# A change to a kernel

A Trainium2 kernel in Tile. Each change is traced through the code before it is run; then its result is given, and at the end why.

## The inputs

From the reference program:

~~~python
D_MODEL = 1024
BATCH = 1
SEQ = 1024
DEPTH = 1
SSM_WIDTH = D_MODEL // 2
SSM_GROUP = 16
SSM_GROUPS = SSM_WIDTH // SSM_GROUP
SSM_STATE = 64
DT_MIN = 0.001
DT_MAX = 0.1
HEAD_DIM = 64
HEADS_PER_GROUP = 4
ATTN_PATTERNS = ((128, 1), (512, 4), (2048, 16))
N_HEADS = HEADS_PER_GROUP * len(ATTN_PATTERNS)
ATTN_WIDTH = N_HEADS * HEAD_DIM
ATTN_OUT_WIDTH = HEADS_PER_GROUP * HEAD_DIM
ROPE_THETA = 10000.0
N_BRANCHES = 2
IN_WIDTH = SSM_WIDTH + 3 * ATTN_WIDTH + N_BRANCHES * D_MODEL
D_FF = -(-8 * D_MODEL // (3 * 256)) * 256
CONV_WIDTH = 3
LN_EPS = 1e-5
NEG_INF = -1e30
DEEPNORM_ALPHA = (2 * DEPTH) ** 0.25
DEEPNORM_BETA = (8 * DEPTH) ** -0.25
kernel_name = "hybrid_s5_dilated_attn_convffn_deepnorm"
~~~

The reference program's inputs, by name, type and shape:

~~~text
x: float32 [1, 1024, 1024]
positions: int32 [1, 1024]
w_in: float32 [1, 1024, 4864]
b_in: float32 [1, 4864]
ssm_lam_re: float32 [1, 2, 32, 64]
ssm_lam_im: float32 [1, 2, 32, 64]
ssm_log_dt: float32 [1, 2, 32]
ssm_b_re: float32 [1, 2, 32, 64, 16]
ssm_b_im: float32 [1, 2, 32, 64, 16]
ssm_c_re: float32 [1, 2, 32, 16, 64]
ssm_c_im: float32 [1, 2, 32, 16, 64]
ssm_d: float32 [1, 512]
w_glu_v: float32 [1, 512, 1024]
w_glu_g: float32 [1, 512, 1024]
w_attn_br: float32 [1, 256, 1024]
w_out: float32 [1, 1024, 1024]
ln1_g: float32 [1, 1024]
ln1_b: float32 [1, 1024]
w_up: float32 [1, 1024, 5632]
conv_w: float32 [1, 3, 5632]
conv_b: float32 [1, 5632]
w_down: float32 [1, 2816, 1024]
ln2_g: float32 [1, 1024]
ln2_b: float32 [1, 1024]
~~~

## The kernel

This version passes the check below. Parts that the changes do not touch are left out, as marked.

~~~python
import math
from contextlib import ExitStack
import numpy as np
import concourse.bass as bass
from concourse import mybir
F32 = mybir.dt.float32
F32R = mybir.dt.float32r
I32 = mybir.dt.int32
AF = mybir.ActivationFunctionType
ALU = mybir.AluOpType
PSUM = bass.MemoryType.PSUM
DRAM = bass.MemoryType.DRAM
P = 128
S = 1024
D = 1024
KT = 8
NG = 32
NST = 64
NCH = 16
SSMW = 512
HD = 64
NFF = 22
ALPHA = 2.0 ** 0.25
EPS = 1e-5
RMAGIC = 12582912.0
NEG = -1e30
TCK = {"schedule_with_timeline_sim": True}
DILS = (1, 4, 16)
LAG = 3
GATES0 = 8
KEEP = 5
def _parts(value, bits, n):
    out, rest = [], value
    for _ in range(n - 1):
        e = math.floor(math.log2(abs(rest))) - bits + 1
        p = math.floor(rest / 2.0 ** e) * 2.0 ** e
        out.append(p)
        rest -= p
    out.append(float(np.float32(rest)))
    return out
PI_PARTS = _parts(math.pi, 8, 4)
TWO_PI_PARTS = [2.0 * p for p in PI_PARTS]
INV_PI = float(np.float32(1.0 / math.pi))
INV_2PI = float(np.float32(0.5 / math.pi))
TWO_PI_DN = float(np.nextafter(np.float32(2.0 * math.pi), np.float32(0)))
if TWO_PI_DN * 0.5 > math.pi:
    TWO_PI_DN = float(np.nextafter(np.float32(TWO_PI_DN), np.float32(0)))
PI_DN = float(np.nextafter(np.float32(math.pi), np.float32(0)))
_OUTS = [((S, D), "float32")]
# ... lines 50 to 67 left out
def prepare(inp):
# ... lines 69 to 77 left out
    def ftiles(m):
        n = m.shape[1] // P
        return c(m.reshape(-1, P, n, P).transpose(2, 1, 0, 3).reshape(n, P, -1))
    o["wq"] = ftiles(w[:, 512:1280])
    o["wk"] = ftiles(w[:, 1280:2048])
# ... lines 83 to 89 left out
    o["lam"] = c(np.tile(np.concatenate(lam, axis=1), (2, 1)))
# ... lines 91 to 107 left out
class K:
    def __init__(self, tc, A, out, dbg=None):
        self.tc, self.nc, self.A, self.out, self.dbg = tc, tc.nc, A, out, dbg or {}
        self.pinned = False
    def pool(self, name, bufs, space=bass.MemoryType.SB, side=None):
        return self.tc.tile_pool(name=name, bufs=bufs, space=space, side=side, reuse_waits="tile")
    def tt(self, out, a, b, op, eng=None):
        (eng or self.nc.vector).tensor_tensor(out, a, b, op)
    def ts(self, out, a, s1, op0, s2=None, op1=None, eng=None):
        e = eng or self.nc.vector
        if op1 is None:
            e.tensor_scalar(out, a, s1, None, op0)
        else:
            e.tensor_scalar(out, a, s1, s2, op0, op1)
    def stt(self, out, a, s, b, op0, op1):
        self.nc.vector.scalar_tensor_tensor(out, a, s, b, op0, op1)
    def act(self, out, a, f, **kw):
        self.nc.scalar.activation(out, a, f, **kw)
    def split(self, raw, hi, lo, lo_eng):
        self.act(hi, raw, AF.Copy)
        lo_eng.tensor_tensor(lo, raw, hi.bitcast(F32), ALU.subtract)
    def load_w(self, src, eng=None, keep=None):
        nc, r = self.nc, self.ring
        raw = r.tile([P, 1024], F32, tag="raw", name="raw")
        nc.sync.dma_start(raw, src)
        if keep:
            self.n_kept = getattr(self, "n_kept", 0) + 1
        hi, lo = ((keep.tile([P, 1024], F32R, name=f"w{t}{self.n_kept}") if keep else r.tile([P, 1024], F32R, tag=t, name=f"w{t}"))
                  for t in ("hi", "lo"))
        self.split(raw, hi, lo, eng or nc.gpsimd)
        return hi, lo
    def mm(self, *args, **kw):
        self.pin(self.nc.tensor.matmul(*args, **kw))
    def transpose(self, out, a):
        self.pin(self.nc.tensor.transpose(out, a, self.ident))
    def pin(self, ins):
        if self.pinned:
            self.tc.keep_in_program_order(ins)
    def mm3_steps(self, ps, terms):
        n = len(terms)
        for i, (ah, al, bh, bl) in enumerate(terms):
            self.mm(ps, ah, bh, start=(i == 0), stop=False)
            yield
            self.mm(ps, ah, bl, start=False, stop=False)
            yield
            self.mm(ps, al, bh, start=False, stop=(i == n - 1))
            yield
    def mm3(self, ps, terms):
        for _ in self.mm3_steps(ps, terms):
            pass
    def rint(self, out, a):
        self.ts(out, a, RMAGIC, ALU.add, RMAGIC, ALU.subtract)
    def run(self, upto="all"):
        tc, nc, A = self.tc, self.nc, self.A
        with ExitStack() as ctx:
            cst = ctx.enter_context(self.pool("cst", 1))
            self.ring = ctx.enter_context(self.pool("ring", 3))
            dram = ctx.enter_context(tc.tile_pool(name="dram", bufs=1, space=DRAM))
            self.gd = [dram.tile([P, S], F32, name=f"gd{i}") for i in range(16)]
            self.qkd = [dram.tile([192, S], F32, name=f"qkd{i}") for i in range(12)]
            self.csd = [dram.tile([P, 256], F32, name=f"csd{i}") for i in range(3)]
            self.vd = [dram.tile([S, 256], F32, name=f"vd{i}") for i in range(3)]
            self.zd = [dram.tile([P, 1024], F32, name=f"zd{i}") for i in range(4)]
            self.hd = [dram.tile([P, D], F32, name=f"hd{i}") for i in range(8)]
            self.kd = [dram.tile([P, 240], F32, name=f"kd{i}") for i in range(8)]
            self.atd = [dram.tile([S, 264], F32, name=f"atd{i}") for i in range(2)]
            cbig = cst.tile([P, 320 + 3 * P], F32, name="cbig")
            self.csm = csm = cst.tile([P, 8], F32, name="csm")
# ... lines 176 to 183 left out
            with ExitStack() as cx:
# ... lines 185 to 188 left out
                for k in range(KT):
                    self.xh.append(xp.tile([P, S], F32R, name=f"xh{k}"))
                    self.xl.append(xp.tile([P, S], F32R, name=f"xl{k}"))
# ... lines 192 to 195 left out
                        self.feature_tile(A["wk"][2 * gi + pr], self.bq[:, 6 + 2 * gi + pr:7 + 2 * gi + pr], self.qkd[6 + 2 * gi + pr])
# ... lines 197 to 202 left out
                def gates():
                    for i in range(GATES0, 16):
                        yield from self.feature_steps(A["wg"][i], self.bg[:, i:i + 1], self.gd[i], i == 15)
                self.attention_phase(atp, gates(), (16 - GATES0) * 48)
            mp = right.enter_context(self.pool("mp", 1, side="right"))
            self.mh = mp.tile([P, KT, S], F32R, name="mh")
            self.ml = mp.tile([P, KT, S], F32R, name="ml")
# ... lines 210 to 212 left out
    def feature_tile(self, *args):
        for _ in self.feature_steps(*args):
            pass
    def feature_steps(self, src, bias, dst, last=False):
# ... lines 217 to 219 left out
        cols = [slice(512 * h, 512 * h + 512) for h in range(2)]
        pss = [self.psg.tile([P, 512], F32, tag="a", name="psg") for _ in range(2)]
# ... lines 222 to 229 left out
        for h in range(2):
            c, ps = cols[h], pss[h]
            yield from steps[h]
            o = self.gsb.tile([P, 512], F32, tag="g", name="gout")
# ... lines 234 to 241 left out
    def v_tiles(self, gi):
# ... lines 243 to 245 left out
        for i in range(0, 8, 2):
            o = self.gsb.tile([P, 2, 256], F32, tag="g", name="vout")
            ps = self.psg.tile([P, 2, 256], F32, tag="a", name="psv")
            for e in range(2):
                c = slice(P * (i + e), P * (i + e) + P)
                self.mm3(ps[:, e], [(self.xh[k][:, c], self.xl[k][:, c], wv[k // 4][0][:, k % 4], wv[k // 4][1][:, k % 4])
                                    for k in range(KT)])
            self.tt(o, ps, self.bv[:, 256 * gi:256 * gi + 256].unsqueeze(1).to_broadcast([P, 2, 256]), ALU.add)
            nc.sync.dma_start(self.vd[gi][P * i:P * i + 2 * P, :].rearrange("(e p) f -> p e f", e=2), o)
    def ssm_phase(self, cs, bp):
        tc, nc, A = self.tc, self.nc, self.A
        co = cs.enter_context(self.pool("co", 1))
        self.utm = co.tile([P, NG, 8, NCH], F32, name="utm")
        wts = {}
        with self.pool("xraw", 1) as xr:
            raws = []
            for q in range(2):
                rw = xr.tile([P, 1024], F32, name=f"rawu{q}")
                raws.append(rw)
                for a in range(4):
                    kt = 4 * q + a
                    c = slice(256 * a, 256 * a + 256)
                    nc.sync.dma_start(rw[:, c], A["wu"][0, q][:, c])
                    rx = xr.tile([P, S], F32, name=f"rawx{kt}")
                    raws.append(rx)
                    if kt == 0:
                        for h in range(2):
                            cc = slice(512 * h, 512 * h + 512)
                            nc.sync.dma_start(rx[:, cc], A["xT"][kt][:, cc])
                    else:
                        nc.sync.dma_start(rx, A["xT"][kt])
            bud = co.tile([P, 2, SSMW], F32, name="bud")
            lam = co.tile([P, 2, 64], F32, name="lam")
            ldt = co.tile([P, 64], F32, name="ldt")
# ... lines 280 to 282 left out
            for q in range(2):
                hi = self.ring.tile([P, 1024], F32R, tag="hi", name="uhi")
                lo = self.ring.tile([P, 1024], F32R, tag="lo", name="ulo")
                wts[0, q] = hi, lo
                for a in range(4):
                    kt = 4 * q + a
                    c = slice(256 * a, 256 * a + 256)
                    nc.vector.tensor_copy(hi[:, c], raws[5 * q][:, c])
                    self.tt(lo[:, c], raws[5 * q][:, c], hi[:, c].bitcast(F32), ALU.subtract)
                    for h in range(2 if kt == 0 else 1):
                        cc = slice(512 * h, 512 * h + 512) if kt == 0 else slice(0, S)
                        self.split(raws[5 * q + 1 + a][:, cc], self.xh[kt][:, cc], self.xl[kt][:, cc], nc.vector)
        nc.sync.dma_start(self.cbig, A["cbig"])
# ... lines 296 to 298 left out
        bqg = bp.tile([P, 28], F32, name="bqg")
        self.bq, self.bg = bqg[:, 0:12], bqg[:, 12:28]
        self.bv = bp.tile([P, 768], F32, name="bvt")
# ... lines 302 to 304 left out
        with self.pool("psu", 4, space=PSUM) as psu:
            def evac(s2, half, ps):
                c = slice(256 * half, 256 * half + 256)
                for j in range(2):
                    self.tt(self.utm[:, 16 * half:16 * half + 16, 2 * s2 + j], ps[:, j].rearrange("p (g c) -> p g c", c=NCH),
                            bub[:, c].rearrange("p (g c) -> p g c", c=NCH), ALU.add)
            def lhs(t, kt, s):
                return t[kt][:, 7 - s::8]
            ps = [psu.tile([P, 2, 256], F32, tag="u", name=f"psu{i}") for i in range(4)]
            for kt in range(8):
                wh, wl = (t.rearrange("p (a n) -> p a n", a=4)[:, kt % 4] for t in wts[0, kt // 4])
                for s in range(8):
                    o = ps[s // 2][:, s % 2]
                    a, b = lhs(self.xh, kt, s), lhs(self.xl, kt, s)
                    st = kt == 0 and s % 2 == 0
                    nc.tensor.matmul(o, a, wh, start=st, stop=False, skip_group_check=True)
                    nc.tensor.matmul(o, a, wl, start=False, stop=False, skip_group_check=True)
# ... lines 322 to 324 left out
            for q in range(2):
                wts[1, q] = self.load_w(A["wu"][1, q])
            for s2 in range(4):
                pt = psu.tile([P, 2, 256], F32, tag="u", name="psu_b")
                for j in range(2):
                    terms = []
                    for kt in range(8):
                        wh, wl = (t.rearrange("p (a n) -> p a n", a=4)[:, kt % 4] for t in wts[1, kt // 4])
                        s = 2 * s2 + j
                        terms.append((lhs(self.xh, kt, s), lhs(self.xl, kt, s), wh, wl))
# ... lines 335 to 341 left out
        for cb in range(4):
            z = self.late.tile([P, 8, P], F32, tag="z", name="z", bufs=1)
# ... lines 344 to 347 left out
            for h in range(2):
                zt = self.late.tile([P, 4, P], F32, tag="zt", name="zt", bufs=1)
                pt = pst.tile([P, 4, P], F32, tag="t", name="psz")
# ... lines 351 to 354 left out
    def coefficients(self, co, lre, lim, ldt):
        ts, tt, stt = self.ts, self.tt, self.stt
        nc = self.nc
        n_ = [0]
        def t(shape=(P, 64), dt=F32):
            n_[0] += 1
            return self.tmp.tile(list(shape), dt, tag=f"c{n_[0]}", name=f"c{n_[0]}")
        self.tmpx = self.pool("ctmp", 1, side="right")
        self.tmp = self.tmpx.__enter__()
        def exp_parts(x0, lo, hi, need_e, need_m1):
            x, n, r, p, em = t(), t(), t(), t(), t()
            ts(x, x0, lo, ALU.max, hi, ALU.min)
            ts(n, x, 1.4426950408889634, ALU.mult)
            self.rint(n, n)
            stt(r, n, -0.693359375, x, ALU.mult, ALU.add)
            stt(r, n, 2.12194440e-4, r, ALU.mult, ALU.add)
            ts(p, r, 1.0 / 362880.0, ALU.mult)
            for k in (40320.0, 5040.0, 720.0, 120.0, 24.0, 6.0):
                stt(p, p, 1.0 / k, r, ALU.add, ALU.mult)
            stt(p, p, 0.5, r, ALU.add, ALU.mult)
            tt(em, p, r, ALU.mult)
            tt(em, em, r, ALU.add)
            n1, s1, s2 = t(), t(), t()
            ii = t(dt=I32)
            ts(n1, n, -126.0, ALU.max, 127.0, ALU.min)
            tt(n, n, n1, ALU.subtract)
            ts(n, n, -126.0, ALU.max, 127.0, ALU.min)
            for src, dst in ((n1, s1), (n, s2)):
                ts(dst, src, 127.0, ALU.add, 8388608.0, ALU.mult)
                nc.vector.tensor_copy(ii, dst)
                nc.vector.tensor_copy(dst, ii.bitcast(F32))
            e = m1 = None
            if need_e:
                e = t()
                stt(e, em, 1.0, s1, ALU.add, ALU.mult)
                tt(e, e, s2, ALU.mult)
            if need_m1:
# ... lines 392 to 406 left out
        self.rho = co.tile([P, 64], F32, name="rho")
        nc.vector.tensor_copy(self.rho, e8)
        n, r, r2, e, d = t(), t(), t(), t(), t()
        ts(n, y, INV_PI, ALU.mult)
        self.rint(n, n)
        stt(r, n, -PI_PARTS[0], y, ALU.mult, ALU.add)
        stt(r, n, -PI_PARTS[1], r, ALU.mult, ALU.add)
        rl = t()
        nc.vector.memset(rl, 0.0)
# ... lines 416 to 430 left out
        for k in (13, 11, 9, 7, 5, 3):
            sg = 1.0 if (k // 2) % 2 == 0 else -1.0
            stt(sn, sn, sg / f(k), r2, ALU.add, ALU.mult)
        stt(sn, sn, 1.0, r, ALU.add, ALU.mult)
        ts(cn, r2, 1.0 / f(16), ALU.mult)
        for k in (14, 12, 10, 8, 6, 4, 2):
            sg = 1.0 if (k // 2) % 2 == 0 else -1.0
            stt(cn, cn, sg / f(k), r2, ALU.add, ALU.mult)
        ts(cn, cn, 1.0, ALU.add)
        s2, cx, am1, ar, ai = t(), t(), t(), t(), t()
        stt(s2, sn, 2.0, sn, ALU.mult, ALU.mult)
        ts(cx, s2, -1.0, ALU.mult, 1.0, ALU.add)
        tt(am1, em1, cx, ALU.mult)
        tt(am1, am1, s2, ALU.subtract)
        ts(ar, am1, 1.0, ALU.add)
        stt(ai, sn, 2.0, cn, ALU.mult, ALU.mult)
        tt(ai, ai, ex, ALU.mult)
        den, kr, ki, q = t(), t(), t(), t()
# ... lines 449 to 460 left out
        self.fh = fh = co.tile([P, 64], F32, name="fh")
        self.fl = fl = co.tile([P, 64], F32, name="fl")
        ts(fh, r, INV_PI, ALU.mult)
        ts(fh, fh, 192.0, ALU.add, 192.0, ALU.subtract)
        for part in PI_PARTS:
            stt(r, fh, -part, r, ALU.mult, ALU.add)
        tt(r, r, rl, ALU.add)
        ts(fl, r, INV_PI, ALU.mult)
        for z in (fh, fl):
            ts(z[:, 32:64], z[:, 32:64], -1.0, ALU.mult)
        self.pk = [co.tile([P, 8, 64], F32, name=f"pk{i}") for i in range(2)]
        self.pq = [co.tile([P, 9, 64], F32, name=f"pq{i}") for i in range(2)]
        up, dn = slice(0, 64), slice(64, 128)
        a0, b0 = self.pk[0][:, 0], self.pk[1][:, 0]
        nc.vector.tensor_copy(a0[up], kr[up])
# ... lines 476 to 490 left out
        self.rotary_tables(t)
        self.tmpx.__exit__(None, None, None)
    def rotary_tables(self, t):
        nc, ts = self.nc, self.ts
# ... lines 495 to 502 left out
        for part in TWO_PI_PARTS:
            self.stt(an, nn, -part, an, ALU.mult, ALU.add)
        ts(an, an, PI_DN, ALU.min, -PI_DN, ALU.max)
        for i, z in ((1, -1.0), (2, 1.0)):
            sn = t(q)
# ... lines 508 to 513 left out
    def ssm_u8(self, b, blk, pst, dsk):
        nc = self.nc
        pt = pst.tile([P, 4, P], F32, tag="t", name="psu8")
        for g in range(4):
            nc.tensor.transpose(pt[:, g], self.utm[:, 4 * b + g].rearrange("p s c -> p (s c)"), self.ident)
        u8 = self.late.tile([P, 4, P], F32, tag="u8", name="u8")
        self.act(u8, pt, AF.Copy)
        du = self.late.tile([P, 4, 8, NCH], F32, tag="du", name="du")
        dv = dsk[:, 64 * b:64 * b + 64].rearrange("p (g c) -> p g c", g=4).unsqueeze(2).to_broadcast([P, 4, 8, NCH])
        nc.gpsimd.tensor_tensor(du, self.utm[:, 4 * b:4 * b + 4], dv, ALU.mult)
        return u8, du
    def ssm_block(self, b, blk, pst, pss, psy, u8, du, zv):
        nc, tt, ts = self.nc, self.tt, self.ts
        gp = nc.gpsimd
        up, dn = slice(0, 64), slice(64, 128)
        sgn = self.csm[:, 2:3]
        bc = blk.tile([P, 4, 2, 4, NCH], F32, tag="bc", name="bc")
        for h in range(2):
            nc.scalar.dma_start(bc[64 * h:64 * h + 64].rearrange("p a d g c -> p (a d g c)"), self.A["bc"][b])
        X, CA, XB = {}, {}, {}
        for d in range(2):
            c0 = 32 * d + 4 * b
            cols = slice(c0, c0 + 4)
            def outer(pw, vec, m, rev):
                v = pw[:, ::-1] if rev else pw
                v = v[:, 0:m, cols].rearrange("p l g -> p g l").unsqueeze(3)
                w = bc[:, vec, d].unsqueeze(2)
                return v.to_broadcast([P, 4, m, NCH]), w.to_broadcast([P, 4, m, NCH])
            for which, m, pw, v1, v2 in ((0, 8, self.pk, 0, 1), (1, 9, self.pq, 2, 3)):
                o = (self.late if which else blk).tile([P, 4, m, NCH], F32, tag=f"X{which}{d}", name=f"X{which}{d}", bufs=1 + which)
                q = blk.tile([P, 4, 9, NCH], F32, tag="Xq", name="Xq", bufs=1)[:, :, 0:m]
# ... lines 545 to 554 left out
            xb = blk.tile([P, 4, 2, NCH], F32, tag=f"XB{d}", name=f"XB{d}", bufs=1)
# ... lines 556 to 558 left out
        pk = pst.tile([P, 4, P], F32, tag="t", name="psk")
# ... lines 560 to 564 left out
        kp = blk.tile([P, 240], F32, tag="kp", name="kp", bufs=1)
# ... lines 566 to 569 left out
        M = self.late.tile([P, 4, P], F32, tag="M", name="M")
# ... lines 571 to 574 left out
        for d in range(2):
            pt = pst.tile([P, 4, P], F32, tag="t", name="pst")
            for g in range(4):
                nc.tensor.transpose(pt[:, g], X[d][:, g].rearrange("p a c -> p (a c)"), self.ident)
            win[d] = blk.tile([P, 4, P], F32, tag=f"win{d}", name=f"win{d}", bufs=1)
            self.act(win[d], pt, AF.Copy)
        st = {}
        for d in range(2):
            c0 = 32 * d + 4 * b
            k8 = self.k8.unsqueeze(1).to_broadcast([P, 4, P])
            fh = self.fh[:, c0:c0 + 4].unsqueeze(2).to_broadcast([P, 4, P])
            fl = self.fl[:, c0:c0 + 4].unsqueeze(2).to_broadcast([P, 4, P])
            th = blk.tile([P, 4, P], F32, tag="th", name="th", bufs=1)
            t2 = blk.tile([P, 4, P], F32, tag="t2", name="t2", bufs=1)
            SS = blk.tile([P, 4, P], F32, tag="SS", name="SS")
# ... lines 590 to 597 left out
            CC = blk.tile([P, 4, P], F32, tag="CC", name="CC")
# ... lines 599 to 601 left out
            ps = pss.tile([P, 4, P], F32, tag="s", name="pss")
            for g in range(4):
                nc.tensor.matmul(ps[:, g], win[d][:, g], u8[:, g], start=True, stop=True)
            w1 = blk.tile([P, 4, P], F32, tag="w1", name="w1")
            w2 = blk.tile([P, 4, P], F32, tag="w2", name="w2")
# ... lines 607 to 611 left out
            for g in range(4):
                rho = self.rho[:, c0 + g:c0 + g + 1].to_broadcast([P, P])
                v = slice(None, None, -1) if d else slice(None)
                nc.vector.tensor_tensor_scan(w[:, g, v], rho, w1[:, g, v], 0.0, ALU.mult, ALU.add)
            tt(w2[up], w[dn], SS[dn], ALU.mult)
            tt(w2[dn], w[up], SS[up], ALU.mult)
            (nc.vector if b == 7 else gp).tensor_tensor(w1, w1, CC, ALU.mult)
            sr = self.late.tile([P, 4, P + 2], F32, tag=f"sr{d}", name=f"sr{d}", bufs=1)
# ... lines 620 to 623 left out
        py = psy.tile([P, 4, P], F32, tag="y", name="psy")
# ... lines 625 to 632 left out
    def attention_phase(self, atp, filler, n_filler):
        tc, nc, A, tt = self.tc, self.nc, self.A, self.tt
        gp = nc.gpsimd
        self.at = atp.tile([P, 2, S], F32, name="at")
        with ExitStack() as cx:
            ac = cx.enter_context(self.pool("ac", 1))
            rp = cx.enter_context(self.pool("rp", 6))
            qp = cx.enter_context(self.pool("qp", 2))
            wk = cx.enter_context(self.pool("awk", 2))
            w3 = cx.enter_context(self.pool("aw3", 3))
            pss = cx.enter_context(self.pool("psS", 2, space=PSUM))
            psp = cx.enter_context(self.pool("psP", 2, space=PSUM))
            pso = cx.enter_context(self.pool("psO", 2, space=PSUM))
            COS = ac.tile([P, S], F32, name="cos")
            SIN = ac.tile([P, S], F32, name="sin")
# ... lines 648 to 651 left out
            def prepare_group(gi):
                d = min(DILS[gi], 8)
                ns = S // d
                roped = {}
                for which, off in (("k", 6), ("q", 0)):
                    ro = qp.tile([P, 2, S], F32, tag=which, name=which)
                    for pr in range(2):
                        src = self.qkd[off + 2 * gi + pr]
                        src = src.rearrange("(h r) t -> h r t", h=2)
                        for z in range(2):
                            c = slice(512 * z, 512 * z + 512)
                            qb = rp.tile([P, 512], F32, tag="qb", name="qb")
                            nc.sync.dma_start(qb, src[:, 0:64, c])
                            qs = rp.tile([P, 512], F32, tag="qb", name="qs")
# ... lines 666 to 672 left out
                vt = qp.tile([P, 9, 256], F32, tag="v", name="v")
# ... lines 674 to 688 left out
            for t in range(n_units + 5):
                if t < n_units:
                    gi, i, u = 2 - t // 16, t % 16 // 2, t % 2
                    if t % 16 == 6 and gi > 0:
                        with tc.issue_after(self.rope_load):
                            groups[gi - 1] = prepare_group(gi - 1)
                    if u == 0:
                        st = w3.tile([P, 264], F32, tag="st", name="st")
                        po = pso.tile([P, 4, HD], F32, tag="o", name="pso")
                    parts[t] = self.attend(gi, i, u, groups[gi], st, po, wk, w3, pss, psp)
                for b in (t, t - 1, t - 2, t - 4):
                    if b in parts and next(parts[b], "end") == "end":
                        del parts[b]
                while done < (t + 1) * n_filler // (n_units + 4) and next(filler, "end") != "end":
                    done += 1
            for _ in filler:
                pass
            self.pinned = False
    def attend(self, gi, i, u, group, st, po, wk, w3, pss, psp):
# ... lines 708 to 711 left out
        if d == 1:
            lo, hi = max(0, q0 - 64), min(S, q0 + 192)
            m0 = 64 + lo - (q0 - 64)
            mask = self.band[:, m0:m0 + hi - lo]
# ... lines 716 to 730 left out
        n = hi - lo
        r = slice(64 * u, 64 * u + 64)
        ps = pss.tile([P, 2, 256], F32, tag="S", name="psS")
        for e in range(2):
            self.mm(ps[:, e, 0:n], q[r, e, q0:q0 + P], k[r, e, lo:hi], start=True, stop=True,
                             skip_group_check=True)
        sm = wk.tile([P, 2, 256], F32, tag="sm", name="sm", bufs=3)
        nm = w3.tile([P, 2], F32, tag="nm", name="nm")
# ... lines 739 to 748 left out
        pp = psp.tile([P, 2, 2, P], F32, tag="p", name="psp")
        pt = w3.tile([P, 2, 2, P], F32, tag="pt", name="pt")
        for e in range(2):
            for ci, (c0, cn, _) in enumerate(chunks):
                self.transpose(pp[0:cn, ci, e], sm[:, e, c0:c0 + cn])
        ranges = ([(slice(0, len(chunks)), chunks[0][1])] if len({cn for _, cn, _ in chunks}) == 1 else
                  [(slice(ci, ci + 1), cn) for ci, (_, cn, _) in enumerate(chunks)])
        for cs, cn in ranges:
            if u == 0:
# ... lines 758 to 761 left out
        for e in range(2):
            h = u + 2 * e
            for ci, (c0, cn, vi) in enumerate(chunks):
                self.mm(po[:, h], pt[0:cn, ci, e], vt[0:cn, vi, HD * h:HD * h + HD],
                                 start=(ci == 0), stop=(ci == len(chunks) - 1), skip_group_check=True)
        if u == 0:
            return
        if d != 1:
            self.act(st[:, 0:256], po.rearrange("p h e -> p (h e)"), AF.Copy)
            dst = self.atd[gi - 1]
            if d == 4:
# ... lines 773 to 777 left out
        else:
            acc = self.combine(i, st, po, wk, w3)
            yield
            self.attention_out(i, acc, psp)
    def combine(self, i, st, po, wk, w3):
        nc, tt = self.nc, self.tt
        scale = HD ** -0.5
        og = wk.tile([P, 2, 264], F32, tag="og", name="og", bufs=1)
        for g in range(2):
            nc.sync.dma_start(og[:, g], self.atd[g][P * i:P * i + P, :])
        mx = w3.tile([P, 4], F32, tag="mx", name="mx")
        tt(mx, st[:, 256:260], og[:, 0, 256:260], ALU.max)
        tt(mx, mx, og[:, 1, 256:260], ALU.max)
        e = w3.tile([P, 3, 4], F32, tag="e", name="e")
        dn = w3.tile([P, 3, 4], F32, tag="dn", name="dn")
# ... lines 793 to 803 left out
        acc = wk.tile([P, 4, HD], F32, tag="acc", name="acc", bufs=1)
        t2 = wk.tile([P, 4, HD], F32, tag="acc2", name="acc2", bufs=1)
        def w(g):
            return e[:, g].unsqueeze(2).to_broadcast([P, 4, HD])
        tt(acc, po, w(0), ALU.mult)
        for g in (1, 2):
            tt(t2, src[g][:, 0:256].rearrange("p (h e) -> p h e", h=4), w(g), ALU.mult)
            tt(acc, acc, t2, ALU.add)
        return acc
    def attention_out(self, i, acc, psp):
        ps = psp.tile([P, 512], F32, tag="p", name="psat")
        for j in range(2):
            self.transpose(ps[:, P * j:P * j + P], acc[:, 2 * j:2 * j + 2].rearrange("p h e -> p (h e)"))
        c = slice(P * i, P * i + P)
        v = ps[:, 0:256].rearrange("p (j t) -> p j t", j=2)
        self.act(self.at[:, :, c], v, AF.Copy)
    def layer_norm(self, r, g, b, wk, done, cols=(slice(0, 512), slice(512, 1024))):
        nc = self.nc
        st = wk.tile([P, 4, 6], F32, tag="bst", name="bst")
        n = len(cols)
        for h, c in enumerate(cols):
            nc.vector.bn_stats(st[:, h], r[:, c])
        mv = wk.tile([P, 2], F32, tag="mv", name="mv")
        nc.vector.bn_aggr(mv, st[:, 0:n])
        sd = wk.tile([P, 1], F32, tag="sd", name="sd")
        self.act(sd, mv[:, 1:2], AF.Sqrt, bias=self.csm[:, 5:6])
        nc.vector.reciprocal(sd, sd)
        for h in range(2):
            c = slice(512 * h, 512 * h + 512)
            self.stt(r[:, c], r[:, c], mv[:, 0:1], g[:, c], ALU.subtract, ALU.mult)
            self.stt(r[:, c], r[:, c], sd, b[:, c], ALU.mult, ALU.add)
            done(h, c)
    def mix_phase(self):
        nc, A, tt = self.nc, self.A, self.tt
        with ExitStack() as cx:
# ... lines 839 to 841 left out
            zp = cx.enter_context(self.pool("zp", 2))
            wk = cx.enter_context(self.pool("gwk", 2))
            pa = cx.enter_context(self.pool("pa", 3, space=PSUM, side="right"))
            zh, zl = [], []
            for cb in range(4):
                zh.append(zt.tile([P, S], F32R, name=f"zh{cb}"))
                zl.append(zt.tile([P, S], F32R, name=f"zl{cb}"))
            ath = zt.tile([P, 2, S], F32R, name="ath")
            atl = zt.tile([P, 2, S], F32R, name="atl")
            first = self.load_w(A["wglu"][0])
            zi = []
            for cb in range(4):
                zi.append((zp if cb % 2 == 0 else self.ring).tile([P, S], F32, tag="zi" if cb % 2 == 0 else "raw", name="zi"))
                nc.sync.dma_start(zi[cb], self.zd[cb])
            for h in range(2):
                for cb in range(4):
# ... lines 858 to 861 left out
                    else:
                        self.act(a, v, AF.Copy)
                    tt(b, v, a.bitcast(F32), ALU.subtract, nc.gpsimd if cb % 2 else None)
            sp, ab = {}, {}
            def glu(j):
                wh, wl = first if j == 0 else self.load_w(A["wglu"][j])
                wh, wl = (t.rearrange("p (k f) -> p k f", k=8) for t in (wh, wl))
                for h in range(2):
                    c = slice(512 * h, 512 * h + 512)
                    sg = wk.tile([P, 512], F32, tag="sg", name="sg", bufs=3)
                    nc.sync.dma_start(sg, self.gd[j][:, c])
                    self.act(sg, sg, AF.Sigmoid)
                    ps = {}
                    for m in (1, 0):
                        ps[m] = self.psg.tile([P, 512], F32, tag="a", name=f"psv{m}")
                        self.mm3(ps[m], [(wh[:, 4 * m + k], wl[:, 4 * m + k], zh[k][:, c], zl[k][:, c]) for k in range(4)])
                    gg = wk.tile([P, 512], F32, tag="gg", name="gg")
                    self.act(gg, ps[1], AF.Sigmoid)
                    tt(gg, ps[0], gg, ALU.mult)
                    sp[j, h] = spp.tile([P, 512], F32, tag="sp", name="sp")
                    nc.gpsimd.tensor_tensor(sp[j, h], gg, sg, ALU.mult)
            def mix(j):
                if j % 4 == 0:
                    raw = self.ring.tile([P, 1024], F32, tag="raw", name="abr")
                    nc.sync.dma_start(raw, A["wab"][j // 4])
                    ah = abp.tile([P, 4, 2, P], F32R, name="abh")
                    al = abp.tile([P, 4, 2, P], F32R, name="abl")
                    self.split(raw, ah.rearrange("p a b f -> p (a b f)"), al.rearrange("p a b f -> p (a b f)"), nc.gpsimd)
                    ab[0] = ah, al
                if j == 0:
                    for h in range(2):
                        c = slice(512 * h, 512 * h + 512)
                        self.split(self.at[:, :, c], ath[:, :, c], atl[:, :, c], nc.vector)
                ah, al = ab[0]
                for h in range(2):
                    c = slice(512 * h, 512 * h + 512)
                    ga = wk.tile([P, 512], F32, tag="ga", name="ga", bufs=3)
                    nc.sync.dma_start(ga, self.gd[8 + j][:, c])
                    self.act(ga, ga, AF.Sigmoid)
                    pb = pa.tile([P, 512], F32, tag="a", name="psab")
                    self.mm3(pb, [(ah[:, j % 4, k], al[:, j % 4, k], ath[:, k, c], atl[:, k, c]) for k in range(2)])
                    tt(ga, pb, ga, ALU.mult)
                    nc.gpsimd.tensor_tensor(ga, ga, sp[j, h], ALU.add)
                    self.split(ga, self.mh[:, j, c], self.ml[:, j, c], nc.vector)
            for j in range(KT + LAG):
                if j < KT:
                    glu(j)
                if j >= LAG:
                    mix(j - LAG)
    def ffn(self, right):
        tc, nc, A, tt = self.tc, self.nc, self.A, self.tt
        mh, ml = self.mh, self.ml
        with ExitStack() as ch:
            chh = ExitStack()
            hp = chh.enter_context(self.pool("hp", 1))
            hh = hp.tile([P, KT, S], F32R, name="hh")
            hl = hp.tile([P, KT, S], F32R, name="hl")
            with ExitStack() as cx:
                wk = cx.enter_context(self.pool("owk", 4))
                lw = cx.enter_context(self.pool("lw", 1))
                pt = cx.enter_context(self.pool("ptr", 2, space=PSUM))
                po = [cx.enter_context(self.pool(f"po{z}", 1, space=PSUM)) for z in range(6)]
                bank = {0: 0, 1: 2, 2: 4, 3: 0, 4: 2, 5: 4, 6: 0, 7: 2}
                gb = lw.tile([P, 2, D], F32, name="lngb")
                for z in range(2):
                    nc.sync.dma_start(gb[:, z], A["ln"][z:z + 1].partition_broadcast(P))
                for tiles in ((0, 1, 2), (3, 4, 5), (6, 7)):
                    ps = {(i, n): po[bank[i] + n].tile([P, 512], F32, tag="o", name="pso") for i in tiles for n in range(2)}
                    w = {}
                    for k, i in self.order(KT, tiles):
                        if k not in w:
                            w[k] = self.load_w(A["wo"][k], nc.vector if k % 4 == 3 else None)
                        self.mm_rows(ps, i, k, KT, mh[:, k, P * i:P * i + P], ml[:, k, P * i:P * i + P], w[k])
                    for i in tiles:
                        r = wk.tile([P, D], F32, tag="r", name="r")
                        nc.sync.dma_start(r, A["x"][P * i:P * i + P, :])
                        for n in range(2):
                            c = slice(512 * n, 512 * n + 512)
                            self.stt(r[:, c], r[:, c], ALPHA, ps[i, n], ALU.mult, ALU.add)
                        def transposed(q, c):
                            nc.sync.dma_start(self.hd[i][:, c], r[:, c])
                            tr = pt.tile([P, 4, P], F32, tag="t", name="ptr")
                            for j in range(4):
                                k = 4 * q + j
                                nc.tensor.transpose(tr[:, j], r[:, P * k:P * k + P], self.ident)
                            v = [m[:, 4 * q:4 * q + 4, P * i:P * i + P] for m in (hh, hl)]
                            self.act(v[0], tr, AF.Copy)
                            tt(v[1], tr, v[0].bitcast(F32), ALU.subtract)
                        self.layer_norm(r, gb[:, 0], gb[:, 1], wk, transposed)
            right.close()
            gp_ = ch.enter_context(self.pool("gpool", 1, side="right"))
            G = gp_.tile([P, NFF, S], F32, name="G")
            with ExitStack() as cu:
                wk = cu.enter_context(self.pool("uwk", 2))
                cwp = cu.enter_context(self.pool("cwp", 1))
                pu = [cu.enter_context(self.pool(f"pu{z}", 1, space=PSUM)) for z in range(4)]
                cw = cwp.tile([P, NFF * 8], F32, name="cwt")
                nc.scalar.dma_start(cw, A["cw"])
                for j in range(NFF):
                    ws, ps, cv = [], [], []
                    for m in range(2):
                        wh, wl = self.load_w(A["wup"][j, m])
                        ws.append([t.rearrange("p (k f) -> p k f", k=KT) for t in (wh, wl)])
                        ps.append(pu[(3, 1, 2, 0)[(2 * j + m) % 4]].tile([P, S], F32, tag="u", name="psup"))
                    for h in range(2):
                        c = slice(512 * h, 512 * h + 512)
                        for m in range(2):
                            wh, wl = ws[m]
                            self.mm3(ps[m][:, c], [(wh[:, k], wl[:, k], hh[:, k, c], hl[:, k, c]) for k in range(KT)])
                    for m in range(2):
                        w0 = 8 * j + 4 * m
                        y = wk.tile([P, S], F32, tag=f"cv{m}", name="cv")
                        self.act(y, ps[m], AF.Identity, scale=cw[:, w0 + 1:w0 + 2], bias=cw[:, w0 + 3:w0 + 4])
                        self.stt(y[:, 1:S], ps[m][:, 0:S - 1], cw[:, w0:w0 + 1], y[:, 1:S], ALU.mult, ALU.add)
                        self.stt(y[:, 0:S - 1], ps[m][:, 1:S], cw[:, w0 + 2:w0 + 3], y[:, 0:S - 1], ALU.mult, ALU.add)
                        cv.append(y)
                    self.act(cv[0], cv[0], AF.Gelu)
                    tt(G[:, j], cv[0], cv[1], ALU.mult)
            chh.close()
            with ExitStack() as cd:
                wk = cd.enter_context(self.pool("dwk", 2))
                lw = cd.enter_context(self.pool("lw2", 1))
                po = [cd.enter_context(self.pool(f"po{z}", 1, space=PSUM)) for z in range(8)]
                gb = lw.tile([P, 2, D], F32, name="lngb2")
                for z in range(2):
                    nc.sync.dma_start(gb[:, z], A["ln"][2 + z:3 + z].partition_broadcast(P))
                bank = {0: 0, 1: 6, 2: 2, 3: 4, 4: 0, 5: 6, 6: 2, 7: 4}
                kept = {}
                for tiles in ((0, 1, 2), (3, 4, 5), (6, 7)):
                    ps = {(i, n): po[bank[i] + n].tile([P, 512], F32, tag="o", name="pso2") for i in tiles for n in range(2)}
                    wd = P * len(tiles)
                    t0 = P * tiles[0]
                    w = {}
                    def operands(k):
                        if k in w:
                            return w[k]
                        if k < NFF - KEEP:
                            wts = self.load_w(A["wd"][k], nc.vector if len(tiles) == 2 and k % 3 == 2 else None)
                        else:
                            if k not in kept:
                                kept[k] = self.load_w(A["wd"][k], None, lw)
                            wts = kept[k]
                        if k == 0 and t0 == 0:
                            a = self.ring.tile([P, 384], F32R, tag="hi", name="ghi0")
                            b = self.ring.tile([P, 384], F32R, tag="lo", name="glo0")
                        else:
                            a = wk.tile([P, 384], F32R, tag="ghi", name="ghi", bufs=KEEP + 1)
                            b = wk.tile([P, 384], F32R, tag="glo", name="glo", bufs=KEEP + 1)
                        self.split(G[:, k, t0:t0 + wd], a[:, 0:wd], b[:, 0:wd], nc.vector)
                        w[k] = wts, a, b
                        return w[k]
                    def rows(i, k, cols=(slice(0, 512), slice(512, 1024))):
                        wts, a, b = operands(k)
                        c = slice(P * (i - tiles[0]), P * (i - tiles[0]) + P)
                        self.mm_rows(ps, i, k, NFF, a[:, c], b[:, c], wts, cols)
                    end = range(NFF - KEEP, NFF)
                    for k, i in self.order(NFF - KEEP, tiles, KEEP):
                        rows(i, k)
                    for i in tiles:
                        cut = (0, 512, 768, 1024) if i == 7 else (0, 512, 1024)
                        cols = [slice(c0, c1) for c0, c1 in zip(cut, cut[1:])]
                        if i == 7:
                            for c in cols:
                                for k in end:
                                    rows(i, k, (c,))
                        else:
                            for k in end:
                                rows(i, k)
                        r = wk.tile([P, D], F32, tag="r2", name="r2")
                        nc.sync.dma_start(r, self.hd[i])
                        for c in cols:
                            self.stt(r[:, c], r[:, c], ALPHA, ps[i, c.start // 512][:, c.start % 512:(c.stop - 1) % 512 + 1], ALU.mult, ALU.add)
                        def store(h, c):
                            nc.sync.dma_start(self.out[P * i:P * i + P, c], r[:, c])
                        self.layer_norm(r, gb[:, 0], gb[:, 1], wk, store, cols)
    @staticmethod
    def order(n, tiles, after=0):
        for k0 in range(0, n, 2):
            ks = range(k0, min(k0 + 2, n))
            if k0 == 0 or (k0 + 2 >= n and not after):
                yield from ((k, i) for i in tiles for k in ks)
            else:
                yield from ((k, i) for k in ks for i in tiles)
    def mm_rows(self, ps, i, k, n, ah, al, w, cols=(slice(0, 512), slice(512, 1024))):
        mm = self.nc.tensor.matmul
        for c in cols:
            o = ps[i, c.start // 512][:, c.start % 512:(c.stop - 1) % 512 + 1]
            mm(o, ah, w[0][:, c], start=(k == 0), stop=False, skip_group_check=True)
            mm(o, ah, w[1][:, c], start=False, stop=False, skip_group_check=True)
            mm(o, al, w[0][:, c], start=False, stop=(k == n - 1), skip_group_check=True)
def kernel(**inputs):
    import concourse.bacc as bacc
    import concourse.tile as tile
    from concourse.bass_utils import run_bass_kernel_spmd
    arrays = prepare(inputs)
    nc = bacc.Bacc("TRN2", target_bir_lowering=False, num_devices=1)
    A = {n: nc.dram_tensor(n, a.shape, mybir.dt.from_np(a.dtype), kind="ExternalInput").ap() for n, a in arrays.items()}
    shape, dtype = _OUTS[0]
    out = nc.dram_tensor("out_0_dram", shape, mybir.dt.from_np(np.dtype(dtype)), kind="ExternalOutput").ap()
# ... lines 1061 to 1065 left out
~~~

## The check

Each version is built for the chip and then run in the instruction-level simulator with its race detector on. The run must end, and the outputs must be finite and agree with the reference within bounds. A version can fail by a data race, a semaphore race, a deadlock, NaN or inf, wrong values, a read of memory that it has not written, or a refusal by the build. The simulator fills memory that was never written with NaN and refuses most reads of bytes that still belong to an earlier tile. Tile gives a tile its slot at its first write; tiles of one tag take their slots in the order in which the code first writes them, while other ready work may be reordered; a deadlock over slots is found when the kernel is built.

## Change 1, to the kernel above

~~~diff
--- before.py
+++ after.py
@@ -991,16 +991,19 @@
                     ps = {(i, n): po[bank[i] + n].tile([P, 512], F32, tag="o", name="pso2") for i in tiles for n in range(2)}
                     wd = P * len(tiles)
                     t0 = P * tiles[0]
-                    w = {}
+                    w, wts = {}, {}
                     def operands(k):
                         if k in w:
                             return w[k]
-                        if k < NFF - KEEP:
-                            wts = self.load_w(A["wd"][k], nc.vector if len(tiles) == 2 and k % 3 == 2 else None)
-                        else:
-                            if k not in kept:
-                                kept[k] = self.load_w(A["wd"][k], None, lw)
-                            wts = kept[k]
+                        for z in range(k, min(k + 3, NFF)):
+                            if z in wts:
+                                continue
+                            if z < NFF - KEEP:
+                                wts[z] = self.load_w(A["wd"][z], nc.vector if len(tiles) == 2 and z % 3 == 2 else None)
+                            else:
+                                if z not in kept:
+                                    kept[z] = self.load_w(A["wd"][z], None, lw)
+                                wts[z] = kept[z]
                         if k == 0 and t0 == 0:
                             a = self.ring.tile([P, 384], F32R, tag="hi", name="ghi0")
                             b = self.ring.tile([P, 384], F32R, tag="lo", name="glo0")
@@ -1008,12 +1011,12 @@
                             a = wk.tile([P, 384], F32R, tag="ghi", name="ghi", bufs=KEEP + 1)
                             b = wk.tile([P, 384], F32R, tag="glo", name="glo", bufs=KEEP + 1)
                         self.split(G[:, k, t0:t0 + wd], a[:, 0:wd], b[:, 0:wd], nc.vector)
-                        w[k] = wts, a, b
+                        w[k] = wts[k], a, b
                         return w[k]
                     def rows(i, k, cols=(slice(0, 512), slice(512, 1024))):
-                        wts, a, b = operands(k)
+                        wk_, a, b = operands(k)
                         c = slice(P * (i - tiles[0]), P * (i - tiles[0]) + P)
-                        self.mm_rows(ps, i, k, NFF, a[:, c], b[:, c], wts, cols)
+                        self.mm_rows(ps, i, k, NFF, a[:, c], b[:, c], wk_, cols)
                     end = range(NFF - KEEP, NFF)
                     for k, i in self.order(NFF - KEEP, tiles, KEEP):
                         rows(i, k)
~~~

### Trace

1. The hunks, in order.
- Hunk 1a: `w = {}` becomes `w, wts = {}, {}`. This gives each tile group a fresh dict `wts` beside `w`.
- Hunk 1b: in `operands(k)` the load of row k becomes a loop `for z in range(k, min(k + 3, NFF))`, which loads rows k, k+1 and k+2 where they are missing. It touches ring tags "raw", "hi" and "lo", and the kept tiles in `lw`.
- Hunk 2a: `w[k] = wts, a, b` becomes `w[k] = wts[k], a, b`.
- Hunk 2b: `rows` unpacks into `wk_` instead of `wts`, and passes `wk_` to `mm_rows`. No PSUM bank, shape or index of a matmul changes.

2. Names. Does any assignment inside `operands` make `wts` local and so unbound? The body only does `wts[z] = ...`, which is an item store, so `wts` resolves to the dict of the enclosing loop body. `rows` no longer assigns `wts`. `wk_` does not hide the pool `wk`, which `operands` uses for `a` and `b`. `z` is local to `operands`, so the `for z in range(2)` outside is unaffected. `wts[k]` is always filled because z starts at k. Names are sound.

3. Values. `load_w(A["wd"][z], ...)` takes row z and stores it under z, and the matmul for k takes `wts[k]`. The engine choice moves to `z % 3 == 2`, which for each row equals the old `k % 3 == 2`. For z of 17 to 21, `kept[z]` is filled once in group (0, 1, 2) and reused later. Row 17 is now loaded at k=15, row 18 at k=16. The loads of the kept rows keep their increasing order, and the names from `n_kept` stay distinct. The count of kept tiles is still 5 pairs, and no pool has a new tag or buffer count, so space is unchanged.

4. Slots of the ring. `self.ring = ctx.enter_context(self.pool("ring", 3))` gives 3 slots per tag. `load_w` without `keep` takes `r.tile([P, 1024], F32R, tag=t, ...)` for t "hi" and "lo", with no `bufs` override. The special case takes `a = self.ring.tile([P, 384], F32R, tag="hi", name="ghi0")` and `b` under tag "lo". How many "hi" tiles must be live together at the first trip?

5. The first trip as it was. `order(17, (0, 1, 2), 5)` has k0=0 and ks=(0, 1), and yields (0,0), (1,0), (0,1), (1,1), (0,2), (1,2). The old first writes of "hi" ran w0, ghi0, w1: three tiles for three slots. The matmuls for k=0 and k=1 need only these, plus `ghi` for k=1 from `wk`. Row 2 came fourth and could wait for w0, whose last reader is the (0,2) step and does not depend on row 2. That fits exactly.

6. The first trip now. `rows(0, 0)` calls `operands(0)` with `w` and `wts` empty.
- z=0: `load_w` writes w0 "hi" through `self.act(hi, raw, AF.Copy)` and w0 "lo" through the subtraction.
- z=1: the same for w1.
- z=2: the same for w2.
- Then, because `k == 0 and t0 == 0`, ghi0 and glo0 are taken from the ring, and `self.split(G[:, k, t0:t0 + wd], a[:, 0:wd], ...)` writes them first.
The order of first writes under "hi" is now w0, w1, w2, ghi0. Tiles of one tag get slots in that order, so ghi0 is the fourth with three slots and must wait until w0, w1 or w2 is released.

7. Can any of those three be released before ghi0 is written?
- w0: its readers include `mm(o, ah, w[0][:, c], ...)` of step (0,0), where `ah` is `a[:, c]`, a slice of ghi0. That matmul needs ghi0 written. So w0's release waits on ghi0.
- w1: its matmul readers are steps (1,0), (1,1), (1,2). Their `a` is a `wk` tile of tag "ghi", so the operand itself does not need ghi0. They accumulate into the same `ps[i, n]` with `start=(k == 0)`: (0,0) writes the bank before (1,0) in code, a write-after-write on the same PSUM tile. Tile tracks that dependency, so (1,0) waits for (0,0), which waits for ghi0.
- w2: its matmuls write the same `ps[i, n]` after k=0 and k=1, and wait likewise.
No release of the three is independent of ghi0.

8. Could earlier "hi" tiles alter the count? Uses from the FFN up phase come before, and their readers do not depend on the down phase, so they are released and the three slots go in turn to w0, w1 and w2. An earlier tile could only take a slot away. Could reordering put ghi0 in front of w1 or w2? The first writes of one tag keep the code's order, so it cannot. The cycle is closed: ghi0's write waits for a slot, the slot for w0's matmuls, and those for ghi0. Tag "lo" has the same cycle with glo0, as `mm(o, al, w[0][:, c], ...)` reads both w0 hi and glo0.

9. The "raw" tag: each raw is read only by its own split, so it drains without matmuls. Nothing is added there.

10. Groups (3, 4, 5) and (6, 7). Here `t0` is not 0, so `a` comes from `wk` with `bufs=KEEP + 1`, 6 slots. At k=0 w0, w1 and w2 fill the ring. At step (1,3) `operands(1)` asks for row 3, whose "hi" waits for w0. The matmul readers of w0 are steps (0,3), (0,4) and (0,5), which need only w0, `a` and `b` for k=0 and their own PSUM tiles. The writes of `a` for k=1 are under another tag and may go ahead. No forced cycle shows here, though it is tighter than before.

11. Middle and end. At k=8 with rows 8 and 9 present, row 10 needs the slot of row 7, whose matmuls come earlier and depend on nothing later. At k=15 and k=16 the new rows are 17 and 18, written into `lw` tiles with single slots of their own. The end loop at k=21 has `range(21, 22)`. All of these close.

12. Weighing. Names, values, bounds and space hold. The slot cycle at `operands(0)` of group (0, 1, 2) exists on every schedule, since same-tag first writes are ordered and every matmul that reads one of the three holders follows ghi0. Such a cycle is met while the build assigns slots, before any value or race could be examined. Some lines of `ffn` may be left out, but the ring's size, `load_w` and this loop are printed. The forecast is a deadlock over the ring slots of tags "hi" and "lo".

Verdict before the run: it deadlocks (chance of passing: 3 in 100).

### Result

The version deadlocked.

~~~text
DeadlockException: Deadlock detected!
Tile r2_11438 (needed by I-11439, InstDMACopy from kernel.py::1034) is waiting for a slot of tag 'r2' (without tag= or offset=, a tile's tag is its name) of pool 'dwk' (bufs=2); all of that tag's slots are held by r2_11342, r2_11390.
Tile ghi0_10804 (needed by I-10806, InstActivation from kernel.py::125) is waiting for a slot of tag 'hi' of pool 'ring' (bufs=3); all of that tag's slots are held by whi_10788, whi_10794, whi_10800.
Tile ghi_11000 (needed by I-11002, InstActivation from kernel.py::125) is waiting for a slot of tag 'ghi' (without tag= or offset=, a tile's tag is its name) of pool 'dwk' (bufs=6); all of that tag's slots are held by ghi_10820, ghi_10860, ghi_10888, ghi_10916, ghi_10944, ghi_10972.
Tile raw_10910 (needed by I-10911, InstDMACopy from kernel.py::132) is waiting for a slot of tag 'raw' (without tag= or offset=, a tile's tag is its name) of pool 'ring' (bufs=3); all of that tag's slots are held by raw_10814, raw_10854, raw_10882.
If the tiles on a line above must be live at the same time, raise bufs= for their tag or give some of them another tag.
  line 1064, in kernel: with tile.TileContext(nc, **TCK) as tc:
~~~

## Trying a fix

Steps 6 and 7 found it: the message's line for `ghi0_10804` names tag 'hi' of `ring`, bufs=3, held by `whi_10788`, `whi_10794` and `whi_10800`, the trace's w0, w1 and w2. The repair must get ghi0 and glo0 written before row 2.

~~~diff
--- before.py
+++ after.py
@@ -996,5 +996,5 @@
                         if k in w:
                             return w[k]
-                        for z in range(k, min(k + 3, NFF)):
+                        for z in range(k, min(k + (3 if k or t0 else 2), NFF)):
                             if z in wts:
                                 continue
~~~

First writes under "hi" and "lo" become w0, w1, ghi0 or glo0, w2, w3. The first three fill the slots; w2 and w3 wait for w0 and ghi0, whose readers at k=0 need neither. Row 1's `ghi` has another tag. The risk is that those waiting prefetches precede the freeing matmuls in code, so other work must pass them; the message shows later `ghi` tiles doing so. No space is added, and passing is likely. Chance of passing: 88 in 100.

The patched version passed the check.

The run confirms that loading two rows in the first call breaks the cycle, and that the window of three rows, cut off at `NFF`, passes in every other call; it was not run on a chip. The patch cures the fault. It gives up only the early request for row 2 in that first call. The cause's "must get ghi0 and glo0 written before row 2" is too strong: taking both from `wk`, as the other calls do, would also break the cycle.

## Why change 1 failed

The deciding rule, from the stated check, is that tiles of one tag are first written in code order over a fixed number of slots, so a tile can deadlock when every holder's release depends on it. The lines were protected before because `operands` loaded one row per call: row 0, `ghi0` and row 1 were the first three tiles, and row 2 came after all the matmuls of the first two rows in code.

On a chip. The build stops while the instructions are being ordered, so no program exists and nothing reaches a chip.

The trace in hindsight. The forecast of a deadlock was right, and steps 6 and 7, with step 8 on tag "hi", decided it. Step 8 is false on tag "lo", and so is step 12 where it names that tag: w0's "lo" tile is read only by `mm(o, ah, w[1][:, c], ...)`, which needs ghi0 but not glo0 and comes before the first matmul with glo0 in each bank. So glo0 has no such cycle of its own; it waits through ghi0, which its split reads. The message names no "lo" tile. Step 9 is false: "it drains without matmuls". A raw tile is released only after its split, the split writes "hi" and "lo" tiles, and their slots wait for matmuls. The message shows `raw_10814`, `raw_10854` and `raw_10882` still holding their slots. The doubt in step 12 was needless: no mark of left-out lines stands in `ffn`. The patched version keeps three rows in the later groups and at the middle and end, so its pass bears out steps 10 and 11.

To carry over. When a prefetch is moved ahead of another tile of the same tag, count the first writes in code order up to the last read of the earliest holder. If they exceed the slots, check whether any holder can be released without the tile that waits.
